# Weight streaming: how the low half of each float32r weight split is produced

A Trainium2 kernel in Tile, reviewed for correctness before it was run.

## The reference

~~~python
import math
import jax, jax.numpy as jnp
from jax import lax
import numpy as np
D_MODEL = 2048
BATCH = 1
SEQ = 512
DEPTH = 1
CHUNK = 64
CONV_WIDTH = D_MODEL
CONV_K = 3
SSM_WIDTH = D_MODEL // 2
SSM_GROUP = 16
SSM_GROUPS = SSM_WIDTH // SSM_GROUP
SSM_STATE = 64
DT_MIN = 0.001
DT_MAX = 0.1
RMS_EPS = 1e-6
_SIZES = (CONV_WIDTH, CONV_WIDTH, CONV_WIDTH, CONV_WIDTH,
          SSM_WIDTH, SSM_WIDTH,
          D_MODEL, D_MODEL)
N_IN = int(sum(_SIZES))
SPLITS = tuple(int(s) for s in np.cumsum(_SIZES)[:-1])
kernel_name = "hybrid_conv_s5_gated_encoder"
def rmsnorm(x, g):
    x32 = x.astype(jnp.float32)
    y = x32 * lax.rsqrt(jnp.mean(x32 * x32, axis=-1, keepdims=True) + RMS_EPS)
    return (y * g.astype(jnp.float32)).astype(x.dtype)
def causal_depthwise_conv(v, w):
    L = v.shape[1]
    vp = jnp.pad(v, ((0, 0), (CONV_K - 1, 0), (0, 0)))
    out = w[0] * vp[:, 0:L]
    for k in range(1, CONV_K):
        out = out + w[k] * vp[:, k:k + L]
    return out
def s5_scan(u, a_re, a_im, log_dt, b_re, b_im, c_re, c_im, d_skip):
    bsz, L, _ = u.shape
    f32 = jnp.float32
    ug = u.astype(f32).reshape(bsz, L, SSM_GROUPS, SSM_GROUP)
    lam = lax.complex(a_re.astype(f32), a_im.astype(f32))
    dt = jnp.exp(log_dt.astype(f32))[:, None]
    lam_bar = jnp.exp(lam * dt)
    b = lax.complex(b_re.astype(f32), b_im.astype(f32))
    b_bar = ((lam_bar - 1.0) / lam)[..., None] * b
    bu = jnp.einsum('gpc,blgc->blgp', b_bar, ug.astype(jnp.complex64))
    a = jnp.broadcast_to(lam_bar, bu.shape)
    def combine(e1, e2):
        a1, h1 = e1
        a2, h2 = e2
        return a1 * a2, a2 * h1 + h2
    _, h = lax.associative_scan(combine, (a, bu), axis=1)
    c = lax.complex(c_re.astype(f32), c_im.astype(f32))
    y = jnp.einsum('gcp,blgp->blgc', c, h).real + d_skip.astype(f32) * ug
    return y.reshape(bsz, L, SSM_WIDTH)
def hybrid_layer(x, norm_g, w_in, conv_w, w_out_a, a_re, a_im, log_dt, b_re, b_im,
                 c_re, c_im, d_skip, w_glu, b_glu, w_out_b, w_o):
    h = rmsnorm(x, norm_g)
    proj = jnp.einsum('bld,dn->bln', h, w_in)
    v, bg, cg, za, u, zb, ga, gb = jnp.split(proj, SPLITS, axis=-1)
    ya = bg * causal_depthwise_conv(cg * v, conv_w)
    ya = jnp.einsum('blc,cd->bld', ya * jax.nn.silu(za), w_out_a)
    yb = jax.nn.gelu(s5_scan(u, a_re, a_im, log_dt, b_re, b_im, c_re, c_im, d_skip))
    yb = yb * jax.nn.sigmoid(jnp.einsum('blc,ce->ble', yb, w_glu.astype(jnp.float32))
                             + b_glu.astype(jnp.float32))
    yb = yb.astype(x.dtype)
    yb = jnp.einsum('blc,cd->bld', yb * jax.nn.silu(zb), w_out_b)
    m = jax.nn.sigmoid(ga) * ya + jax.nn.sigmoid(gb) * yb
    return x + jnp.einsum('bld,de->ble', m, w_o)
def setup_inputs(seed: int = 0) -> dict:
    key = jax.random.key(seed)
    ks = jax.random.split(key, 20)
    f32 = jnp.float32
    n = lambda k, shape, s: jax.random.normal(k, shape, f32) * s
    res_scale = 1.0 / math.sqrt(2.0 * DEPTH)
    G, P, c = SSM_GROUPS, SSM_STATE, SSM_GROUP
    a_im_base = math.pi * jnp.arange(P, dtype=f32)
    return {
        "x": n(ks[0], (BATCH, SEQ, D_MODEL), 1.0),
        "norm_g": 1.0 + n(ks[1], (DEPTH, D_MODEL), 0.02),
        "w_in": n(ks[2], (DEPTH, D_MODEL, N_IN), D_MODEL ** -0.5),
        "conv_w": n(ks[3], (DEPTH, CONV_K, CONV_WIDTH), CONV_K ** -0.5),
        "w_out_a": n(ks[4], (DEPTH, CONV_WIDTH, D_MODEL), CONV_WIDTH ** -0.5),
        "a_re": -0.5 + n(ks[5], (DEPTH, G, P), 0.01),
        "a_im": a_im_base + n(ks[6], (DEPTH, G, P), 0.01),
        "log_dt": jax.random.uniform(ks[7], (DEPTH, G), f32,
                                     math.log(DT_MIN), math.log(DT_MAX)),
        "b_re": n(ks[8], (DEPTH, G, P, c), (2.0 * c) ** -0.5),
        "b_im": n(ks[9], (DEPTH, G, P, c), (2.0 * c) ** -0.5),
        "c_re": n(ks[10], (DEPTH, G, c, P), (2.0 * P) ** -0.5),
        "c_im": n(ks[11], (DEPTH, G, c, P), (2.0 * P) ** -0.5),
        "d_skip": n(ks[12], (DEPTH, G, c), 1.0),
        "w_glu": n(ks[13], (DEPTH, SSM_WIDTH, SSM_WIDTH), SSM_WIDTH ** -0.5),
        "b_glu": n(ks[14], (DEPTH, SSM_WIDTH), 0.02),
        "w_out_b": n(ks[15], (DEPTH, SSM_WIDTH, D_MODEL), SSM_WIDTH ** -0.5),
        "w_o": n(ks[16], (DEPTH, D_MODEL, D_MODEL), D_MODEL ** -0.5 * res_scale),
        "final_g": 1.0 + n(ks[17], (D_MODEL,), 0.02),
    }
def reference(x, norm_g, w_in, conv_w, w_out_a, a_re, a_im, log_dt, b_re, b_im,
              c_re, c_im, d_skip, w_glu, b_glu, w_out_b, w_o, final_g):
    for i in range(DEPTH):
        x = hybrid_layer(x, norm_g[i], w_in[i], conv_w[i], w_out_a[i], a_re[i], a_im[i],
                         log_dt[i], b_re[i], b_im[i], c_re[i], c_im[i], d_skip[i],
                         w_glu[i], b_glu[i], w_out_b[i], w_o[i])
    return rmsnorm(x, final_g)
_drawn_inputs = setup_inputs
def setup_inputs(seed=0):
    import zlib
    import numpy as np
    out = dict(_drawn_inputs(seed))
    spreads = {}
    factors = {'norm_g': 5.742,
     'a_re': 64.0,
     'a_im': 64.0,
     'log_dt': 64.0,
     'b_re': 64.0,
     'b_im': 64.0,
     'c_re': 64.0,
     'c_im': 64.0,
     'b_glu': 200.0,
     'final_g': 22.465,
     'd_skip': 4.719,
     'w_glu': 6.535,
     'w_out_b': 4.125}
    for name, (base, spread) in spreads.items():
        noise = np.random.default_rng([zlib.crc32(name.encode()), seed]).standard_normal(out[name].shape)
        drawn = base * np.exp(spread * noise) if base else spread * noise
        out[name] = __import__('jax').numpy.asarray(drawn.astype(out[name].dtype))
    for name, factor in factors.items():
        out[name] = (out[name] * factor).astype(out[name].dtype)
    return out
~~~

## The kernel before

This version passed the check below.

~~~python
from contextlib import ExitStack
import numpy as np
import concourse.bass as bass
import concourse.tile as tile
from concourse import mybir
from concourse._compat import with_exitstack
F32 = mybir.dt.float32
F32R = mybir.dt.float32r
I32 = mybir.dt.int32
AF = mybir.ActivationFunctionType
ALU = mybir.AluOpType
ADD, SUB, MUL = ALU.add, ALU.subtract, ALU.mult
P = 128
L = 512
D = 2048
KD = D // P
NG, NP, NC = 64, 64, 16
NQ = NG // 2
NB = 4
QB = NQ // NB
T = 4
NCH = L // T
SLOT = 1024
EPS = 1e-6
MAGIC = 12582912.0
RATE = 1.5
PRATE = 1.0
WARM = 9
class Ctx:
    pass
def _ew(nc):
    v = nc.vector
    def tt(o, a, b, op):
        return v.tensor_tensor(out=o, in0=a, in1=b, op=op)
    def ts(o, a, s1, op0, s2=None, op1=None):
        if op1 is None:
            return v.tensor_scalar(out=o, in0=a, scalar1=s1, scalar2=None, op0=op0)
        return v.tensor_scalar(out=o, in0=a, scalar1=s1, scalar2=s2, op0=op0, op1=op1)
    def stt(o, a, s, b, op0, op1):
        return v.scalar_tensor_tensor(out=o, in0=a, scalar=s, in1=b, op0=op0, op1=op1)
    return tt, ts, stt
def ssm_params(c, par, scratch):
    nc = c.nc
    tt, ts, stt = _ew(nc)
    W = 96
    a_t = c.r4.tile([P, 3, W], F32, tag="r4", name="ssm_par")
    keep = c.r4.tile([P, 14, 2, NQ], F32, tag="r4", name="ssm_keep")
    pw, ap, coef = keep[:, 0:5], keep[:, 5:13], keep[:, 13]
    nc.gpsimd.dma_start(a_t, par)
    views = []
    def new():
        if not views:
            blk = c.r4.tile([P, 10, W], F32, tag="r4", name="ssm_tmp")
            views.extend(blk[:, i, :] for i in range(9, -1, -1))
        return views.pop()
    are, aim, ldt = (a_t[:, i, :] for i in range(3))
    yield
    def exp(x):
        xc, n, t, y, r, z = new(), new(), new(), new(), new(), new()
        ts(xc, x, -150.0, ALU.max, 150.0, ALU.min)
        ts(n, xc, 1.44269504088896341, MUL, MAGIC, ADD)
        ts(n, n, MAGIC, SUB)
        stt(r, n, -0.693359375, xc, MUL, ADD)
        stt(r, n, 2.12194440e-4, r, MUL, ADD)
        yield
        tt(z, r, r, MUL)
        ts(y, r, 1.9875691500e-4, MUL)
        for co in (1.3981999507e-3, 8.3334519073e-3, 4.1665795894e-2, 1.6666665459e-1):
            stt(y, y, co, r, ADD, MUL)
        stt(y, y, 5.0000001201e-1, z, ADD, MUL)
        tt(y, y, r, ADD)
        ts(y, y, 1.0, ADD)
        yield
        for _ in range(2):
            ts(t, n, -127.0, ALU.max, 127.0, ALU.min)
            tt(n, n, t, SUB)
            e = t.bitcast(I32)
            ts(z, t, 127.0, ADD, 8388608.0, MUL)
            nc.vector.tensor_copy(e, z)
            tt(y, y, t, MUL)
        yield
        return y
    def sincos(x):
        n, r, z, t = new(), new(), new(), new()
        s, co, b0, b1 = new(), new(), new(), new()
        ts(n, x, 0.636619772367581343, MUL, MAGIC, ADD)
        ts(n, n, MAGIC, SUB)
        stt(r, n, -1.5703125, x, MUL, ADD)
        stt(r, n, -4.837512969970703125e-4, r, MUL, ADD)
        stt(r, n, -7.54978995489188216e-8, r, MUL, ADD)
        tt(z, r, r, MUL)
        yield
        ts(t, z, -1.9515295891e-4, MUL)
        stt(t, t, 8.3321608736e-3, z, ADD, MUL)
        stt(t, t, -1.6666654611e-1, z, ADD, MUL)
        tt(t, t, r, MUL)
        tt(s, t, r, ADD)
        ts(t, z, 2.443315711809948e-5, MUL)
        stt(t, t, -1.388731625493765e-3, z, ADD, MUL)
        stt(t, t, 4.166664568298827e-2, z, ADD, MUL)
        ts(t, t, -0.5, ADD)
        tt(t, t, z, MUL)
        ts(co, t, 1.0, ADD)
        yield
        ts(t, n, 0.25, MUL, -0.375, ADD)
        ts(t, t, MAGIC, ADD)
        ts(t, t, MAGIC, SUB)
        stt(n, t, -4.0, n, MUL, ADD)
        ts(b1, n, 0.5, MUL, -0.25, ADD)
        ts(b1, b1, MAGIC, ADD)
        ts(b1, b1, MAGIC, SUB)
        stt(b0, b1, -2.0, n, MUL, ADD)
        ts(b1, b1, -2.0, MUL, 1.0, ADD)
        yield
        ts(t, b0, -1.0, MUL, 1.0, ADD)
        sn, cs = r, z
        tt(n, s, b0, MUL)
        tt(sn, s, t, MUL)
        tt(cs, co, t, MUL)
        tt(co, co, b0, MUL)
        tt(sn, sn, co, ADD)
        tt(cs, cs, n, SUB)
        tt(sn, sn, b1, MUL)
        tt(cs, cs, b1, MUL)
        yield
        return sn, cs
    def cmul(o_re, o_im, ar, ai, br, bi, t):
        tt(o_re, ar, br, MUL)
        tt(t, ai, bi, MUL)
        tt(o_re, o_re, t, SUB)
        tt(o_im, ar, bi, MUL)
        tt(t, ai, br, MUL)
        tt(o_im, o_im, t, ADD)
    dt = yield from exp(ldt)
    lre, lim = new(), new()
    tt(lre, are, dt, MUL)
    tt(lim, aim, dt, MUL)
    er = yield from exp(lre)
    sn, cs = yield from sincos(lim)
    p1r, p1i, t = new(), new(), new()
    tt(p1r, er, cs, MUL)
    tt(p1i, er, sn, MUL)
    yield
    d, rc, nr, cfr, cfi = new(), new(), new(), new(), new()
    tt(d, are, are, MUL)
    tt(t, aim, aim, MUL)
    tt(d, d, t, ADD)
    nc.vector.reciprocal(out=rc, in_=d)
    tt(t, d, rc, MUL)
    ts(t, t, -1.0, MUL, 2.0, ADD)
    tt(rc, rc, t, MUL)
    ts(nr, p1r, 1.0, SUB)
    tt(cfr, nr, are, MUL)
    tt(t, p1i, aim, MUL)
    tt(cfr, cfr, t, ADD)
    tt(cfr, cfr, rc, MUL)
    tt(cfi, p1i, are, MUL)
    tt(t, nr, aim, MUL)
    tt(cfi, cfi, t, SUB)
    tt(cfi, cfi, rc, MUL)
    yield
    E = slice(0, NQ)
    nc.vector.memset(pw[:, 0, 0, :], 1.0)
    nc.vector.memset(pw[:, 0, 1, :], 0.0)
    nc.vector.tensor_copy(pw[:, 1, 0, :], p1r[:, E])
    nc.vector.tensor_copy(pw[:, 1, 1, :], p1i[:, E])
    t32 = t[:, E]
    for o, a, b in ((2, 1, 1), (3, 2, 1), (4, 2, 2)):
        cmul(pw[:, o, 0, :], pw[:, o, 1, :], pw[:, a, 0, :], pw[:, a, 1, :],
             pw[:, b, 0, :], pw[:, b, 1, :], t32)
        yield
    nc.vector.tensor_copy(coef[:, 0, :], cfr[:, E])
    nc.vector.tensor_copy(coef[:, 1, :], cfi[:, E])
    nc.vector.tensor_copy(ap[:, 0], pw[:, 4])
    for o, a, b in ((1, 0, 0), (2, 1, 0), (3, 1, 1), (4, 3, 0), (5, 3, 1), (6, 3, 2), (7, 3, 3)):
        cmul(ap[:, o, 0, :], ap[:, o, 1, :], ap[:, a, 0, :], ap[:, a, 1, :],
             ap[:, b, 0, :], ap[:, b, 1, :], t32)
        yield
    H = slice(0, NG)
    S = slice(NQ, W)
    wn = c.r4.tile([P, T, 2, NP], F32, tag="r4", name="ssm_wn")
    nc.vector.tensor_copy(wn[H, T - 1, 0, :], cfr[H, S])
    nc.vector.tensor_copy(wn[H, T - 1, 1, :], cfi[H, S])
    for s in range(T - 2, -1, -1):
        cmul(wn[H, s, 0, :], wn[H, s, 1, :], wn[H, s + 1, 0, :], wn[H, s + 1, 1, :],
             p1r[H, S], p1i[H, S], t[H, S])
        yield
    nc.gpsimd.dma_start(scratch, wn[H])
    c.pw, c.coef, c.ap = pw, coef, ap
    yield
class Block:
    def __init__(self, c, b, uy, scratch, bs_d, be_d, ce_d, d_d, msk):
        self.c, self.b, self.uy, self.scratch = c, b, uy, scratch
        self.bs_d, self.be_d, self.ce_d, self.d_d, self.msk = bs_d, be_d, ce_d, d_d, msk
        self.q0 = b * QB
        self.rows = slice(b * 32, (b + 1) * 32)
    def new(self, shape, name):
        t = self.c.r4.tile(shape, F32, tag="r4", name="ssm_" + name)
        return t
    def front(self):
        c, nc, b, q0, msk = self.c, self.c.nc, self.b, self.q0, self.msk
        tt, ts, stt = _ew(nc)
        u4 = self.u4 = self.new([P, QB, NCH], "u4")
        for s in range(T):
            nc.gpsimd.dma_start(u4[s * 32:(s + 1) * 32], self.uy[self.rows, :, s, :])
        wb = self.new([P, QB, 2, NP], "wb")
        sc = self.scratch.rearrange("(q g) s r p -> s g q (r p)", g=2)
        for s in range(T):
            for g2 in range(2):
                r0 = s * 32 + g2 * 16
                nc.gpsimd.dma_start(
                    wb[r0:r0 + 16].rearrange("c q r p -> c q (r p)"),
                    sc[s, g2, q0:q0 + QB, :].unsqueeze(0).to_broadcast([16, QB, 2 * NP]))
        bs = self.new([P, QB, 2, NP], "bs")
        nc.gpsimd.dma_start(bs, self.bs_d[b])
        smal = self.new([P, QB, 2, 2, NC], "bc")
        nc.gpsimd.dma_start(smal[:, :, 0], self.be_d[b])
        nc.gpsimd.dma_start(smal[:, :, 1], self.ce_d[b])
        yield
        self.F = []
        cr, ci = smal[:, :, 1, 0, :], smal[:, :, 1, 1, :]
        shp = [P, QB, NC]
        ft = self.new([P, QB, 5, NC], "ft")
        for ri in range(2):
            f = self.new([P, QB, 5, NC], "f")
            for tau in range(5):
                pr = c.pw[:, tau, 0, q0:q0 + QB].unsqueeze(2).to_broadcast(shp)
                pi = c.pw[:, tau, 1, q0:q0 + QB].unsqueeze(2).to_broadcast(shp)
                tt(ft[:, :, tau, :], ci, pi if ri == 0 else pr, MUL)
                tt(f[:, :, tau, :], cr, pr if ri == 0 else pi, MUL)
                if tau == 2:
                    yield
            if ri == 0:
                tt(f, f, ft, SUB)
            else:
                fl = f.rearrange("p q t c -> p (q t c)")
                stt(fl, fl, -1.0, ft.rearrange("p q t c -> p (q t c)"), MUL, SUB)
            self.F.append(f)
            yield
        br, bi = smal[:, :, 0, 0, :], smal[:, :, 0, 1, :]
        kr = c.coef[:, 0, q0:q0 + QB].unsqueeze(2).to_broadcast(shp)
        ki = c.coef[:, 1, q0:q0 + QB].unsqueeze(2).to_broadcast(shp)
        self.bb = bb = [self.new([P, QB, T, 2, NC], "bb") for _ in range(2)]
        bt = [ft[:, :, i, :] for i in range(4)]
        tt(bt[0], br, kr, MUL)
        tt(bt[1], bi, ki, MUL)
        tt(bt[2], br, ki, MUL)
        tt(bt[3], bi, kr, MUL)
        tt(bt[0], bt[0], bt[1], SUB)
        tt(bt[2], bt[2], bt[3], ADD)
        for ri in range(2):
            nc.gpsimd.memset(bb[ri], 0.0)
            for g2 in range(2):
                hp = slice(g2 * 64, (g2 + 1) * 64)
                nc.scalar.copy(bb[ri][hp, :, :, g2, :],
                               bt[2 * ri][hp].unsqueeze(2).to_broadcast([64, QB, T, NC]))
        yield
        self.sl = []
        tmp = self.new([P, QB, 2, NP], "t")
        for ri in range(2):
            if ri == 0:
                tt(tmp, wb, bs, MUL)
                tt(tmp[:, :, 0, :], tmp[:, :, 0, :], tmp[:, :, 1, :], SUB)
            else:
                tt(tmp[:, :, 0, :], wb[:, :, 0, :], bs[:, :, 1, :], MUL)
                tt(tmp[:, :, 1, :], wb[:, :, 1, :], bs[:, :, 0, :], MUL)
                tt(tmp[:, :, 0, :], tmp[:, :, 0, :], tmp[:, :, 1, :], ADD)
            yield
            m = self.new([P, QB, 2, NP], "sl")
            for g2 in range(2):
                nc.scalar.activation(m[:, :, g2, :], tmp[:, :, 0, :], AF.Copy, scale=msk[:, g2:g2 + 1])
            self.sl.append(m)
            yield
    def pe1(self):
        c, nc = self.c, self.c.nc
        self.hs = []
        for ri in range(2):
            h = self.new([P, QB, NCH], "h")
            for half in range(2):
                ps = c.psum()
                for i in range(4):
                    q = half * 4 + i
                    nc.tensor.matmul(ps[:, i * NCH:(i + 1) * NCH],
                                     self.sl[ri][:, q].rearrange("p g s -> p (g s)"),
                                     self.u4[:, q, :], start=True, stop=True)
                nc.scalar.copy(h[:, half * 4:half * 4 + 4, :].rearrange("p q k -> p (q k)"), ps)
                yield
            self.hs.append(h)
        kp = self.kp = c.psum()
        for q in range(QB):
            for ri in range(2):
                nc.tensor.matmul(kp[:, q * 64:(q + 1) * 64],
                                 self.bb[ri][:, q].rearrange("p t g c -> p (t g c)"),
                                 self.F[ri][:, q, 0:T].rearrange("p t c -> p (t c)"),
                                 start=ri == 0, stop=ri == 1)
        yield
    def post(self):
        c, nc, msk = self.c, self.c.nc, self.msk
        tt, ts, stt = _ew(nc)
        mi = self.mi = self.new([P, QB, T, 2, NC], "mi")
        nc.gpsimd.memset(mi, 0.0)
        kv = self.kp.rearrange("p (q t c) -> p q t c", t=T, c=NC)
        for s in range(T):
            hp = slice(s * 32, (s + 1) * 32)
            for g2 in range(2):
                ts(mi[hp, :, s:T, g2, :], kv[hp, :, 0:T - s, :], msk[hp, g2:g2 + 1], MUL)
            if s % 2:
                yield
        self.el = []
        for ri in range(2):
            e = self.new([P, QB, T, 2, NC], "el")
            nc.gpsimd.memset(e, 0.0)
            for g2 in range(2):
                hp = slice(g2 * 64, (g2 + 1) * 64)
                nc.scalar.copy(e[hp, :, :, g2, :], self.F[ri][hp, :, 1:5, :])
            self.el.append(e)
        yield
    def scan(self):
        c, nc, q0 = self.c, self.c.nc, self.q0
        tt, ts, stt = _ew(nc)
        NBK, BK = 16, 8
        hr, hi = (h.rearrange("p q (b i) -> p q b i", i=BK) for h in self.hs)
        tmp2 = self.new([P, 2, 4, QB * NBK], "t2")
        def apow(n, ri):
            return c.ap[:, n, ri, q0:q0 + QB]
        def step(k, n, dst, src, Ar, Ai):
            t = [tmp2[:, k % 2, j, 0:n] for j in range(4)]
            if n > QB:
                t = [v.rearrange("p (q b) -> p q b", q=QB) for v in t]
            (pr, pi), (dr, di) = src, dst
            tt(t[0], pr, Ar, MUL)
            tt(t[1], pi, Ai, MUL)
            tt(t[2], pr, Ai, MUL)
            tt(t[3], pi, Ar, MUL)
            tt(t[0], t[0], t[1], SUB)
            tt(t[2], t[2], t[3], ADD)
            tt(dr, dr, t[0], ADD)
            tt(di, di, t[2], ADD)
        shp = [P, QB, NBK]
        Ar, Ai = (apow(0, r).unsqueeze(2).to_broadcast(shp) for r in range(2))
        for i in range(1, BK):
            step(i, QB * NBK, (hr[:, :, :, i], hi[:, :, :, i]),
                 (hr[:, :, :, i - 1], hi[:, :, :, i - 1]), Ar, Ai)
            yield
        for k in range(1, NBK):
            step(k, QB, (hr[:, :, k, BK - 1], hi[:, :, k, BK - 1]),
                 (hr[:, :, k - 1, BK - 1], hi[:, :, k - 1, BK - 1]),
                 apow(BK - 1, 0), apow(BK - 1, 1))
            if k % 2 == 0:
                yield
        shp = [P, QB, NBK - 1]
        src = (hr[:, :, 0:NBK - 1, BK - 1], hi[:, :, 0:NBK - 1, BK - 1])
        for i in range(BK - 1):
            step(i, QB * (NBK - 1), (hr[:, :, 1:, i], hi[:, :, 1:, i]), src,
                 apow(i, 0).unsqueeze(2).to_broadcast(shp), apow(i, 1).unsqueeze(2).to_broadcast(shp))
            yield
    def pe2(self):
        c, nc, u4 = self.c, self.c.nc, self.u4
        tt, ts, stt = _ew(nc)
        ysb = self.new([P, QB, NCH], "y")
        for half in range(2):
            ps = c.psum()
            for i in range(4):
                q = half * 4 + i
                o = ps[:, i * NCH:(i + 1) * NCH]
                nc.tensor.matmul(o, self.mi[:, q].rearrange("p t g c -> p (t g c)"), u4[:, q, :],
                                 start=True, stop=False)
                for ri in range(2):
                    nc.tensor.matmul(o[:, 1:NCH], self.el[ri][:, q].rearrange("p t g c -> p (t g c)"),
                                     self.hs[ri][:, q, 0:NCH - 1], start=False, stop=ri == 1)
            for i in range(4):
                q = half * 4 + i
                stt(ysb[:, q, :], u4[:, q, :], self.d_d[:, self.q0 + q:self.q0 + q + 1],
                    ps[:, i * NCH:(i + 1) * NCH], MUL, ADD)
            yield
        for t_ in range(T):
            nc.gpsimd.dma_start(self.uy[self.rows, :, t_, :], ysb[t_ * 32:(t_ + 1) * 32])
        yield
def ssm_blocks(blocks):
    n = len(blocks)
    yield from blocks[0].front()
    for i, k in enumerate(blocks):
        yield from k.pe1()
        if i:
            yield from blocks[i - 1].pe2()
        yield from k.post()
        if i + 1 < n:
            yield from blocks[i + 1].front()
        yield from k.scan()
    for _ in range(4):
        yield
    yield from blocks[-1].pe2()
class WStream:
    def __init__(self, c, ahead):
        self.c, self.ahead = c, ahead
        self.todo, self.ready = [], []
    def add(self, src, resident=False):
        self.todo.append((src, resident))
    def load(self, first=None):
        if not self.todo:
            return
        c = self.c
        nc = c.nc
        src, resident = self.todo.pop(0)
        n = src.shape[1] * src.shape[2] if len(src.shape) == 3 else src.shape[1]
        flat = src.rearrange("p a b -> p (a b)") if len(src.shape) == 3 else src
        raw = c.wp.tile([P, SLOT], F32, tag="raw", bufs=2, name="w_raw")
        if resident:
            hi = c.r4.tile([P, SLOT], F32R, tag="r4", name="w_hi_r")
            lo = c.r4.tile([P, SLOT], F32R, tag="r4", name="w_lo_r")
        else:
            hi = c.wp.tile([P, SLOT], F32R, tag="hi", bufs=3, name="w_hi")
            lo = c.wp.tile([P, SLOT], F32R, tag="lo", bufs=3, name="w_lo")
        cuts = [0, 256, n] if first else [0, n]
        for a, b in zip(cuts, cuts[1:]):
            nc.sync.dma_start(raw[:, a:b], flat[:, a:b])
        if first:
            first()
        for a, b in zip(cuts, cuts[1:]):
            nc.scalar.copy(hi[:, a:b], raw[:, a:b])
            nc.vector.tensor_tensor(out=lo[:, a:b], in0=raw[:, a:b], in1=hi.bitcast(F32)[:, a:b], op=SUB)
        self.ready.append((hi, lo))
    def get(self):
        while len(self.ready) <= self.ahead and self.todo:
            self.load()
        return self.ready.pop(0)
@with_exitstack
def hybrid_kernel(ctx: ExitStack, tc: tile.TileContext, xT, x, cvec, fg, wu, wu7, wabc,
                  wgz, wgb, wga, wo, par, bs_d, be_d, ce_d, out):
    nc = tc.nc
    tt, ts, stt = _ew(nc)
    act = nc.scalar
    c = Ctx()
    c.nc = nc
    c.cst = ctx.enter_context(tc.tile_pool(name="cst", bufs=1))
    c.wp = ctx.enter_context(tc.tile_pool(name="wp", bufs=2))
    tp = ctx.enter_context(tc.tile_pool(name="tp", bufs=5))
    psp = ctx.enter_context(tc.tile_pool(name="ps", bufs=8, space=bass.MemoryType.PSUM))
    drp = ctx.enter_context(tc.tile_pool(name="dr", bufs=1, space=bass.MemoryType.DRAM))
    c.r4 = ctx.enter_context(tc.tile_pool(name="r4", bufs=36))
    uyp = tc.tile_pool(name="uyp", bufs=1)
    uyp_ctx = uyp.__enter__()
    def psum():
        t = psp.tile([P, L], F32, tag="ps", name="ps")
        return t
    c.psum = psum
    def tmp():
        t = tp.tile([P, L], F32, tag="tmp", name="tmp")
        return t
    def pair():
        t = c.r4.tile([P, 2, L], F32R, tag="r4", name="pair")
        return t
    def split(dst, src):
        act.copy(dst[:, 0], src)
        tt(dst[:, 1], src, dst[:, 0].bitcast(F32), SUB)
    W, W2 = WStream(c, 2), WStream(c, 0)
    for k in range(KD):
        W.add(wu[k])
    for h in range(2):
        W.add(wu7[h])
    for j in range(KD):
        for i in range(4):
            for h in range(2):
                W.add(wabc[j, i, h])
    for m in range(8):
        for h in range(2):
            W.add(wgz[m, 1 + h])
    for m in range(8):
        W.add(wgz[m, 0])
    for j in range(KD):
        for h in range(3):
            W.add(wgb[j, h])
    for j in range(KD):
        for h in range(4):
            W.add(wga[j, h])
    for n4 in range(4):
        for h in range(8):
            (W2 if n4 == 3 and h < 6 else W).add(wo[n4, h], resident=n4 == 3 and h < 6)
    cv_t = c.cst.tile([P, 106], F32, name="cvec_t")
    ng, cw = cv_t[:, 0:16], cv_t[:, 16:64].rearrange("p (k t) -> p k t", t=3)
    bgl, dsk, msk = cv_t[:, 64:72], cv_t[:, 72:104], cv_t[:, 104:106]
    nc.scalar.dma_start(cv_t, cvec)
    ones = c.cst.tile([P, P], F32, name="ones")
    nc.vector.memset(ones, 1.0)
    bgl0 = c.cst.tile([P, 1], F32, name="bgl0")
    nc.vector.memset(bgl0, 0.0)
    warm = c.cst.tile([P, 1], F32, name="warm")
    act.activation(warm, bgl0, AF.Tanh)
    wps = psum()
    for i in range(WARM):
        nc.tensor.matmul(wps[:, :P], ones, ones, start=True, stop=True)
    bgh = c.cst.tile([P, 8], F32, name="bgh")
    ts(bgh, bgl, 0.5, MUL)
    cvp = c.cst.tile([P, L + 2], F32, name="cvp")
    nc.vector.memset(cvp[:, 0:2], 0.0)
    scratch = drp.tile([NG, T, 2, NP], F32, name="ssm_scr")
    yag_d = [drp.tile([P, L], F32, name=f"yag{j}") for j in range(KD)]
    uy = uyp_ctx.tile([P, 8, T, NCH], F32, name="uy")
    bg = []
    owed = [0.0]
    def step(n=1.0):
        owed[0] += n
        while owed[0] >= 1.0:
            owed[0] -= 1.0
            while bg:
                try:
                    next(bg[0])
                    break
                except StopIteration:
                    bg.pop(0)
    def gemm(ps, acts, first=True, last=True, steps=0.0):
        hi, lo = W.get()
        hi, lo = (w.rearrange("p (k n) -> p k n", n=P) for w in (hi, lo))
        for k in range(8):
            a = acts[k]
            nc.tensor.matmul(ps, hi[:, k], a[:, 0], start=first and k == 0, stop=False)
            nc.tensor.matmul(ps, hi[:, k], a[:, 1], start=False, stop=False)
            nc.tensor.matmul(ps, lo[:, k], a[:, 0], start=False, stop=last and k == 7)
        step(steps)
    xs = []
    def load_x(k):
        if k % 2 == 0:
            xt = c.r4.tile([P, 2, L], F32, tag="r4", name="xt")
            xs.extend([xt[:, 0], xt[:, 1]])
        nc.sync.dma_start(xs[k], xT[:, k])
    ss = c.r4.tile([P, 2, L], F32, tag="r4", name="ss")
    rstd = ss[:, 1]
    ss = ss[:, 0]
    def square(k):
        if k == 0:
            act.activation(ss, xs[0], AF.Square)
        else:
            t = tmp()
            act.activation(t, xs[k], AF.Square)
            tt(ss, ss, t, ADD)
    hp = []
    def norm():
        ps = psum()
        nc.tensor.matmul(ps, ones, ss, start=True, stop=True)
        v, r, t = tmp(), tmp(), tmp()
        ts(v, ps, 1.0 / D, MUL, EPS, ADD)
        act.activation(t, v, AF.Sqrt)
        nc.vector.reciprocal(out=r, in_=t)
        yield
        tt(t, r, r, MUL)
        tt(t, t, v, MUL)
        ts(t, t, -0.5, MUL, 1.5, ADD)
        tt(rstd, r, t, MUL)
        yield
        for k in range(KD):
            t = tmp()
            stt(t, xs[k], ng[:, k:k + 1], rstd, MUL, MUL)
            h = pair()
            split(h, t)
            hp.append(h)
            yield
    pu = [psum() for _ in range(7)]
    bg.append(ssm_params(c, par, scratch))
    nrm = norm()
    xgs = []
    def scale_x(k):
        if k < KD:
            xg = pair()
            if k == 0:
                ts(xg[:, 0], xs[k], ng[:, k:k + 1], MUL)
            else:
                act.activation(xg[:, 0], xs[k], AF.Copy, scale=ng[:, k:k + 1])
            stt(xg[:, 1], xs[k], ng[:, k:k + 1], xg[:, 0].bitcast(F32), MUL, SUB)
            xgs.append(xg)
    load_x(0)
    W.load(first=lambda: scale_x(0))
    load_x(1)
    load_x(2)
    for k in range(KD):
        for i in range(2 * k + 3, min(2 * k + 5, KD)):
            load_x(i)
        xg = xgs.pop(0)
        hi, lo = W.get()
        for i in ((1, 2) if k == 0 else (k + 2,)):
            scale_x(i)
        for m in range(7):
            cs = slice(m * P, (m + 1) * P)
            nc.tensor.matmul(pu[m], hi[:, cs], xg[:, 0], start=k == 0, stop=False)
            nc.tensor.matmul(pu[m], hi[:, cs], xg[:, 1], start=False, stop=False)
            nc.tensor.matmul(pu[m], lo[:, cs], xg[:, 0], start=False, stop=k == KD - 1)
        for i in range(2 * k, min(2 * k + 2, KD)):
            square(i)
        if k >= 8:
            for _ in range(2):
                next(nrm, None)
        elif k >= 2:
            step(PRATE)
    for _ in nrm:
        pass
    for m in range(7):
        tt(uy[:, m], pu[m].rearrange("p (k s) -> p s k", s=T),
           rstd.rearrange("p (k s) -> p s k", s=T), MUL)
    ps = psum()
    gemm(ps, hp[:8], last=False)
    gemm(ps, hp[8:], first=False)
    act.copy(uy[:, 7], ps.rearrange("p (k s) -> p s k", s=T))
    yg = []
    def gelu(m):
        y = uy[:, m].rearrange("p s k -> p k s")
        t, u = tmp(), tmp()
        t3, u3 = (v.rearrange("p (k s) -> p k s", s=T) for v in (t, u))
        act.activation(t3, y, AF.Square)
        ts(t, t, 0.044715, MUL, 1.0, ADD)
        tt(t3, t3, y, MUL)
        yield
        act.activation(u, t, AF.Tanh, scale=0.7978845608028654)
        stt(t3, u3, 1.0, y, ADD, MUL)
        g = pair()
        split(g, t)
        yg.append(g)
        yield
    bg.append(ssm_blocks([Block(c, b, uy, scratch, bs_d, be_d, ce_d, dsk, msk) for b in range(NB)]))
    for m in range(8):
        bg.append(gelu(m))
    for j in range(KD):
        for i in range(4):
            ps = psum()
            gemm(ps, hp[:8], last=False, steps=RATE)
            gemm(ps, hp[8:], first=False, steps=RATE)
            if i == 0:
                cg = tmp()
                act.copy(cg, ps)
            elif i == 1:
                tt(cvp[:, 2:], ps, cg, MUL)
                cc = tmp()
                ts(cc, cvp[:, 0:L], cw[:, j, 0:1], MUL)
                stt(cc, cvp[:, 1:L + 1], cw[:, j, 1:2], cc, MUL, ADD)
                stt(cc, cvp[:, 2:L + 2], cw[:, j, 2:3], cc, MUL, ADD)
            elif i == 2:
                th = tmp()
                act.activation(th, ps, AF.Tanh, scale=0.5)
                stt(th, th, 1.0, ps, ADD, MUL)
                tt(cc, cc, th, MUL)
            else:
                ya = tmp()
                tt(ya, ps, cc, MUL)
                nc.gpsimd.dma_start(yag_d[j], ya)
    zb = []
    for m in range(8):
        ps = psum()
        gemm(ps, hp[:8], last=False, steps=RATE)
        gemm(ps, hp[8:], first=False, steps=RATE)
        if m % 2 == 0:
            zt = c.r4.tile([P, 2, L], F32, tag="r4", name="zb")
        tz = tmp()
        act.activation(tz, ps, AF.Tanh, scale=0.5)
        stt(zt[:, m % 2], tz, 1.0, ps, ADD, MUL)
        zb.append(zt[:, m % 2])
    while bg:
        step()
    yb = []
    for m in range(8):
        ps = psum()
        gemm(ps, yg)
        th, g = tmp(), tmp()
        act.activation(th, ps, AF.Tanh, scale=0.25, bias=bgh[:, m:m + 1])
        tt(g, yg[m][:, 0].bitcast(F32), yg[m][:, 1].bitcast(F32), ADD)
        stt(g, th, 1.0, g, ADD, MUL)
        tt(g, g, zb[m], MUL)
        b = pair()
        split(b, g)
        yb.append(b)
    uyp.__exit__(None, None, None)
    r4b = ctx.enter_context(tc.tile_pool(name="r4b", bufs=4))
    yap = []
    yraw = []
    def fetch():
        if len(yraw) < KD:
            t = tmp()
            nc.gpsimd.dma_start(t, yag_d[len(yraw)])
            yraw.append(t)
    def reload():
        k = len(yap)
        fetch()
        t = yraw[k]
        if k < 4:
            p = r4b.tile([P, 2, L], F32R, tag="r4", name="pair_b")
        else:
            p = pair()
        split(p, t)
        yap.append(p)
    tb = []
    for j in range(KD):
        ps = psum()
        gemm(ps, hp[:8], last=False)
        gemm(ps, hp[8:], first=False)
        th = tmp()
        act.activation(th, ps, AF.Tanh, scale=0.5)
        ps = psum()
        gemm(ps, yb)
        if j % 2 == 0:
            tbt = c.r4.tile([P, 2, L], F32, tag="r4", name="tb")
        stt(tbt[:, j % 2], th, 1.0, ps, ADD, MUL)
        tb.append(tbt[:, j % 2])
        if j == 7:
            fetch()
        elif j >= 8:
            reload()
    for j in range(KD):
        ps = psum()
        gemm(ps, hp[:8], last=False)
        gemm(ps, hp[8:], first=False)
        th = tmp()
        act.activation(th, ps, AF.Tanh, scale=0.5)
        while len(yap) < KD:
            reload()
        ps = psum()
        gemm(ps, yap[:8], last=False)
        gemm(ps, yap[8:], first=False)
        stt(th, th, 1.0, ps, ADD, MUL)
        stt(tb[j], tb[j], 0.25, th, MUL, ADD)
    mp = []
    for k in range(KD):
        p = pair()
        split(p, tb[k])
        mp.append(p)
    fgt = [r4b.tile([P, 1024], F32, tag="r4", name="fg") for _ in range(2)]
    for i in range(2):
        nc.gpsimd.dma_start(fgt[i], fg[:, i * 1024:(i + 1) * 1024].to_broadcast([P, 1024]))
    ot = []
    for t in range(4):
        for i in range(2):
            o = c.r4.tile([P, 1024], F32, tag="r4", name="o")
            nc.gpsimd.dma_start(o, x[t * P:(t + 1) * P, i * 1024:(i + 1) * 1024])
            ot.append(o)
    def omm(ps, t, w, kk, first, last, c0=0, c1=L):
        hi, lo = (v.rearrange("p (k n) -> p k n", n=L) for v in w)
        for k2 in range(2):
            a = mp[kk * 2 + k2]
            cs = slice(t * P, (t + 1) * P)
            nc.tensor.matmul(ps, a[:, 0, cs], hi[:, k2, c0:c1], start=first and k2 == 0, stop=False)
            nc.tensor.matmul(ps, a[:, 0, cs], lo[:, k2, c0:c1], start=False, stop=False)
            nc.tensor.matmul(ps, a[:, 1, cs], hi[:, k2, c0:c1], start=False, stop=last and k2 == 1)
    st = c.cst.tile([P, 4, 8], F32, name="st")
    def chunk(t, n4, a=0, b=L):
        return ot[t * 2 + n4 // 2][:, (n4 % 2) * L + a:(n4 % 2) * L + b]
    def gain(n4, a=0, b=L):
        return fgt[n4 // 2][:, (n4 % 2) * L + a:(n4 % 2) * L + b]
    def evac(ps, t, n4, i, a=0, b=L):
        o = chunk(t, n4, a, b)
        stt(o, ps, 0.25, o, MUL, ADD)
        sq = tmp()
        act.activation(sq[:, :b - a], o, AF.Square, accum_out=st[:, t, i:i + 1])
    def add_up(t, i, scale, bias):
        v = st[:, t, 5:6]
        tt(v, st[:, t, 0:1], st[:, t, 1:2], ADD)
        for n in range(2, i):
            tt(v, v, st[:, t, n:n + 1], ADD)
        ts(v, v, scale, MUL, bias, ADD)
    for n4 in range(3):
        pss = [psum() for _ in range(4)]
        for kk in range(8):
            w = W.get()
            for t in range(4):
                omm(pss[t], t, w, kk, kk == 0, kk == 7)
            if n4 == 1 and kk >= 4 or n4 == 2 and kk % 3 == 1:
                W2.load()
        for t in range(4):
            evac(pss[t], t, n4, n4)
    wl = []
    for t in range(4):
        parts = [(0, L)] if t < 3 else [(0, L // 2), (L // 2, L)]
        for n, (a, b) in enumerate(parts):
            ps = psum()[:, :b - a]
            for kk in range(8):
                if t == 0:
                    wl.append(W2.get() if kk < 6 else W.get())
                omm(ps, t, wl[kk], kk, kk == 0, kk == 7, a, b)
            if n == len(parts) - 1:
                add_up(t, 3 + n, 1.0 / D, EPS)
                for i in range(3):
                    tt(chunk(t, i), chunk(t, i), gain(i), MUL)
                if a:
                    tt(chunk(t, 3, 0, a), chunk(t, 3, 0, a), gain(3, 0, a), MUL)
            evac(ps, t, 3, 3 + n, a, b)
        last = st[:, t, 2 + len(parts):3 + len(parts)]
        v, r, s = (st[:, t, i:i + 1] for i in (5, 6, 7))
        stt(v, last, 1.0 / D, v, MUL, ADD)
        act.activation(s, v, AF.Sqrt)
        nc.vector.reciprocal(out=r, in_=s)
        stt(s, r, r, v, MUL, MUL)
        ts(s, s, -0.5, MUL, 1.5, ADD)
        tt(r, r, s, MUL)
        rows = out[t * P:(t + 1) * P]
        act.activation(chunk(t, 2), chunk(t, 2), AF.Copy, scale=r)
        for i in range(2):
            ts(chunk(t, i), chunk(t, i), r, MUL)
            nc.sync.dma_start(rows[:, i * L:(i + 1) * L], chunk(t, i))
        nc.scalar.dma_start(rows[:, 2 * L:3 * L], chunk(t, 2))
        stt(chunk(t, 3, a, b), chunk(t, 3, a, b), r, gain(3, a, b), MUL, MUL)
        if a:
            ts(chunk(t, 3, 0, a), chunk(t, 3, 0, a), r, MUL)
        nc.sync.dma_start(rows[:, 3 * L:], chunk(t, 3))
def _layout(inp):
    f = np.ascontiguousarray
    g = {k: np.asarray(v, dtype=np.float32) for k, v in inp.items()}
    x = g["x"].reshape(L, D)
    w_in = g["w_in"][0]
    uch = np.array([i4 * 256 + m * 32 + r for m in range(8) for i4 in range(4) for r in range(32)])
    def halves(w):
        K, N = w.shape
        return w.reshape(K // 1024, 8, P, N // P, P).transpose(3, 0, 2, 1, 4)
    v, bg, cg, za, u, zb, ga, gb = np.split(w_in, [2048, 4096, 6144, 8192, 9216, 10240, 12288], axis=1)
    u, zb = u[:, uch], zb[:, uch]
    wu = u.reshape(KD, P, 1024)[:, :, :896]
    wu7 = halves(u[:, 896:])[0]
    wabc = np.stack([halves(w) for w in (cg, v, za, bg)], axis=1)
    wgz = np.concatenate([halves(g["w_glu"][0][uch][:, uch]), halves(zb)], axis=1)
    wgb = np.concatenate([halves(gb), halves(g["w_out_b"][0][uch])], axis=1)
    wga = np.concatenate([halves(ga), halves(g["w_out_a"][0])], axis=1)
    wo = g["w_o"][0].reshape(8, 2, P, 4, L).transpose(3, 0, 2, 1, 4)
    xT = x.T.reshape(KD, P, L).transpose(1, 0, 2)
    def states(a):
        return a.reshape(NQ, 2, NP).transpose(1, 2, 0).reshape(P, NQ)
    ldt = np.broadcast_to(g["log_dt"][0][:, None], (NG, NP))
    par = np.stack([np.concatenate([states(a), np.concatenate([a, a], 0)], 1)
                    for a in (g["a_re"][0], g["a_im"][0], ldt)], 1)
    b6 = np.stack([g["b_re"][0], g["b_im"][0]], 0).reshape(2, NB, QB, 2, NP, NC)
    bs = np.broadcast_to(b6.transpose(1, 3, 5, 2, 0, 4)[:, None],
                         (NB, T, 2, NC, QB, 2, NP)).reshape(NB, P, QB, 2, NP)
    be = b6.transpose(1, 3, 4, 2, 0, 5).reshape(NB, P, QB, 2, NC)
    c6 = np.stack([g["c_re"][0], g["c_im"][0]], 0).reshape(2, NB, QB, 2, NC, NP)
    ce = c6.transpose(1, 3, 5, 2, 0, 4).reshape(NB, P, QB, 2, NC)
    cvec = np.zeros((P, 106), np.float32)
    cvec[:, 0:16] = g["norm_g"][0].reshape(KD, P).T
    cvec[:, 16:64] = g["conv_w"][0].reshape(3, KD, P).transpose(2, 1, 0).reshape(P, 48)
    cvec[:, 64:72] = g["b_glu"][0][uch].reshape(8, P).T
    cvec[:, 72:104] = np.tile(g["d_skip"][0].reshape(NQ, 2, NC).transpose(1, 2, 0).reshape(32, NQ), (T, 1))
    for r in range(P):
        cvec[r, 104 + (r // NC) % 2] = 1.0
    return {
        "xT": f(xT), "x": f(x), "cvec": cvec, "fg": f(g["final_g"].reshape(1, D)),
        "wu": f(wu), "wu7": f(wu7), "wabc": f(wabc), "wgz": f(wgz), "wgb": f(wgb),
        "wga": f(wga), "wo": f(wo), "par": f(par), "bs": f(bs), "be": f(be), "ce": f(ce),
    }
_INS = ["xT", "x", "cvec", "fg", "wu", "wu7", "wabc", "wgz", "wgb", "wga", "wo",
        "par", "bs", "be", "ce"]
def kernel(**inputs):
    import concourse.bacc as _bacc
    from concourse.bass_utils import run_bass_kernel_spmd as _run
    nc = _bacc.Bacc("TRN2", target_bir_lowering=False, num_devices=1)
    lay = _layout(inputs)
    arrays, args = {}, []
    for name in _INS:
        a = lay[name]
        arrays[f"in_{name}_dram"] = a
        args.append(nc.dram_tensor(f"in_{name}_dram", a.shape, mybir.dt.from_np(a.dtype),
                                   kind="ExternalInput").ap())
    args.append(nc.dram_tensor("out_0_dram", (L, D), F32, kind="ExternalOutput").ap())
    with tile.TileContext(nc) as tc:
        hybrid_kernel(tc, *args)
    r = _run(nc, [arrays], core_ids=[0])
    return np.asarray(r.results[0]["out_0_dram"]).reshape(1, L, D)
~~~

## The change

Each weight slot is split into a rounded float32r half `hi` and a remainder `lo`, so that three fast matmuls give nearly fp32 accuracy. The change takes the remainder off the Vector engine for streamed slots. The Scalar engine writes `-hi` into `lo`, and an accumulating DMA from the GpSimd queue adds the original weights from DRAM, leaving `raw - hi`. The latency-critical first slot and the resident slots of the last projection keep the Vector subtraction.

~~~diff
--- before.py
+++ after.py
@@ -417,9 +417,13 @@
         if first:
             first()
         for a, b in zip(cuts, cuts[1:]):
             nc.scalar.copy(hi[:, a:b], raw[:, a:b])
-            nc.vector.tensor_tensor(out=lo[:, a:b], in0=raw[:, a:b], in1=hi.bitcast(F32)[:, a:b], op=SUB)
+            if first or resident:
+                nc.vector.tensor_tensor(out=lo[:, a:b], in0=raw[:, a:b], in1=hi.bitcast(F32)[:, a:b], op=SUB)
+            else:
+                nc.scalar.mul(lo[:, a:b], hi.bitcast(F32)[:, a:b], -1.0)
+                nc.gpsimd.dma_start(lo[:, a:b], flat[:, a:b], accum_op=ADD)
         self.ready.append((hi, lo))
     def get(self):
         while len(self.ready) <= self.ahead and self.todo:
             self.load()
~~~

## The check

The check is the build for the chip, then a run in the instruction-level simulator with its race detector on. The run must end, and the outputs must be finite and agree with the reference within bounds. The ways it can end:

A. it passes
B. a data race: two accesses to the same memory (SBUF, PSUM or DRAM) that nothing orders, a PSUM bank conflict among them
C. a semaphore race: a wait that different increments can meet, or an increment or clear that is not ordered with a wait and can change what the wait sees
D. deadlock or hang: instructions wait on each other for ever, whether the build finds the cycle, the simulator stops, or the run times out
E. NaN or inf turns up in an output or on the way
F. wrong values: finite, but they differ from the reference by more than the check allows
G. a read of memory that was never written or still holds another tile's data, or an access out of bounds
H. the build refuses the kernel: no space, an operand or instruction that the hardware rules do not allow, or a check of the builder such as low-precision accumulation
I. the chip stops the program with an error

## The review, before the run

Only `WStream.load` changes. Slots with `first` or `resident` set behave as before. The new path covers 307 of the 308 slots on `W`: `wu` 16 (less the first), `wu7` 2, `wabc` 128, `wgz` 24, `wgb` 48, `wga` 64 and `wo` 26.

**Dtype and legality of the accumulating DMA (least trusted place).** `nc.gpsimd.dma_start(lo[:, a:b], flat[:, a:b], accum_op=ADD)` reads float32 and writes float32r, so one transfer both casts and accumulates. The Trainium skill's "DMA: Bandwidth & Descriptors" allows each feature only on the GpSimd queue and says a float32r destination always casts. The queue is right for both. That page does not forbid the combination, but it does not show it either. A builder rule against casting while accumulating, or against accumulating in float32r, would refuse the kernel here.

**Order of cast and add.** `hi` is `raw` rounded to float32r, and `-hi` is exactly representable, so the multiply by -1.0 loses nothing. If the add runs in fp32 and the result is rounded on the write, `-hi + raw` is exact before rounding. `lo` then has the same value as the old subtraction.

If the source were rounded before the add, the sum would be `-hi + hi = 0`. The `lo` matmuls would contribute nothing and every streamed weight would keep only float32r precision. The author's three-product split suggests the bound would notice. Rounding on the write is the natural reading, so this remains a smaller risk.

**Ordering on `lo`.** ACT writes `-hi`, the DMA reads and rewrites the same bytes, and then PE reads them. These are tracked accesses to one tile. The DMA waits for ACT, and the matmuls wait for DMA completion. The next tenant's first write is an ACT multiply, which waits for the old tile's accessors. Nothing else touches the bytes between the DMA's read and its write.

**DRAM side.** `flat` is an external input that the sync DMA and the GpSimd DMA both only read. No write can race with it.

**Slots.** `raw` has 2 buffers, and `hi` and `lo` have 3 each. `get` fills `ready` to three and pops one. The fourth load therefore comes after the first slot's matmuls in program order. The order of first writes within each tag is unchanged, and `lo` merely gets its first write from ACT. `raw` now has one reader instead of two, so it frees sooner. The last two streamed slots held in `wl` fit, because `W.todo` is then empty.

**Pool queue.** The added DMAs share an in-order queue with the SSM loads, `memset`s and `yag_d` stores. An accumulating DMA may hold those up while it waits for ACT, and ACT may wait for PE to free `lo`. PE's earlier matmuls do not depend on later Pool work, because the engine streams come from one schedule. This costs time but forms no cycle.

**Shapes and coverage.** The non-first path has one cut, `[0, n]`. For `wu`, n is 896, and the loop reads seven blocks of 128 columns, exactly 896. All other slots are 1024 wide and fully written. `flat` is the same contiguous view the sync DMA uses. Every destination element is named once, and each partition row is 4 KiB or less.

**Uninitialised reads.** The accumulate reads `lo`, but the multiply has already written the same `[:, a:b]`, so no NaN enters.

**PSUM and semaphores.** No PSUM access or matmul flag changes. All semaphores are generated by the framework, and no manual waits are added.

**Operands.** `hi.bitcast(F32)` as an ACT input reads initialised 4-byte words, and the float32r output matches the existing `nc.scalar.copy(hi, raw)`. The final producer of `lo` also writes float32r, so the matmul still receives an operand written in its own dtype.

The weights now cross the DMA engines twice, which affects speed only.

Chances: A 0.51, B 0.03, C 0.01, D 0.04, E 0.01, F 0.14, G 0.02, H 0.22, I 0.02.

Forecast: A

## The result

The version passed the check. It also gave the right result on a Trainium2 chip.

## An earlier try

An earlier version of this change deadlocked:

~~~text
DeadlockException: Deadlock detected!
Tile fg_11669 (needed by I-11671, InstDMACopy from kernel.py::728) is waiting for a slot of tag 'r4' of pool 'r4b' (bufs=4); all of that tag's slots are held by pair_b_8776, pair_b_8879, pair_b_8983, pair_b_9086.
Tile pair_9600 (needed by I-9601, InstTensorCopy from kernel.py::458) is waiting for a slot of tag 'r4' of pool 'r4' (bufs=34); all of that tag's slots are held by pair_591, pair_596, pair_632, pair_637, pair_673, pair_678, pair_714, pair_719, pair_755, pair_760, pair_793, pair_798, pair_831, pair_836, pair_841, pair_846, pair_9190, pair_9293, pair_9397, pair_9500, pair_9570, pair_9575, pair_9580, pair_9585, pair_9590, pair_9595, tb_7982, tb_8179, tb_8376, tb_8573, tb_8772, tb_8979, tb_9186, tb_9393.
Tile tmp_9994 (needed by I-9995, InstActivation from kernel.py::713) is waiting for a slot of tag 'tmp' (without tag= or offset=, a tile's tag is its name) of pool 'tp' (bufs=5); all of that tag's slots are held by tmp_9566, tmp_9593, tmp_9598, tmp_9734, tmp_9864.
[cut]
~~~

From that version to this one:

~~~diff
--- before.py
+++ after.py
@@ -409,8 +409,8 @@
             hi = c.r4.tile([P, SLOT], F32R, tag="r4", name="w_hi_r")
             lo = c.r4.tile([P, SLOT], F32R, tag="r4", name="w_lo_r")
         else:
-            hi = c.wp.tile([P, SLOT], F32R, tag="hi", bufs=4, name="w_hi")
-            lo = c.wp.tile([P, SLOT], F32R, tag="lo", bufs=4, name="w_lo")
+            hi = c.wp.tile([P, SLOT], F32R, tag="hi", bufs=3, name="w_hi")
+            lo = c.wp.tile([P, SLOT], F32R, tag="lo", bufs=3, name="w_lo")
         cuts = [0, 256, n] if first else [0, n]
         for a, b in zip(cuts, cuts[1:]):
             nc.sync.dma_start(raw[:, a:b], flat[:, a:b])
@@ -441,7 +441,7 @@
     tp = ctx.enter_context(tc.tile_pool(name="tp", bufs=5))
     psp = ctx.enter_context(tc.tile_pool(name="ps", bufs=8, space=bass.MemoryType.PSUM))
     drp = ctx.enter_context(tc.tile_pool(name="dr", bufs=1, space=bass.MemoryType.DRAM))
-    c.r4 = ctx.enter_context(tc.tile_pool(name="r4", bufs=34))
+    c.r4 = ctx.enter_context(tc.tile_pool(name="r4", bufs=36))
     uyp = tc.tile_pool(name="uyp", bufs=1)
     uyp_ctx = uyp.__enter__()
     def psum():
@@ -457,7 +457,7 @@
     def split(dst, src):
         act.copy(dst[:, 0], src)
         tt(dst[:, 1], src, dst[:, 0].bitcast(F32), SUB)
-    W, W2 = WStream(c, 3), WStream(c, 0)
+    W, W2 = WStream(c, 2), WStream(c, 0)
     for k in range(KD):
         W.add(wu[k])
     for h in range(2):
~~~

## Why

**Ordering on `lo`.** Three engines touch each streamed `lo` slot. The Scalar engine writes it with `nc.scalar.mul(lo[:, a:b], hi.bitcast(F32)[:, a:b], -1.0)`. The GpSimd-queue DMA then reads and rewrites it with `accum_op=ADD`, and the Tensor engine reads it in `gemm`, `omm` or the `pu` loop. All three name the same tile, so Tile generates the waits.

This matters more than for a plain copy. The DMA page of the Trainium skill says nothing holds the bytes between an accumulate's read and its write. A second unordered writer could lose data. Here there is none: the two statements cover the same `[:, a:b]`, and the next tenant's first write is another `mul` that waits for the old tile's accessors. Writing fewer columns in `mul` than the DMA accumulates would have made the DMA read bytes that the new tile had not written.

**Queue and dtype.** The same page ties accumulate and cast to the GpSimd queue, and `nc.gpsimd.dma_start` is that queue. Issuing it from `nc.sync`, beside the `raw` load, would break that rule. The pass shows that a float32 source accumulated into a float32r destination is accepted.

**Numbers.** Negating `hi` is exact, so `-hi + raw` is the old remainder if rounding comes after the add. Rounding the source first, in the same way as the copy into `hi`, would give `-hi + hi = 0` and leave only float32r weights. The pass, and the right result on the chip, fit rounding after the add. No bitwise comparison of `lo` is shown. Whether the bounds would catch an all-zero `lo` was not run.

**Weight slots.** `get` loads while `len(self.ready) <= self.ahead`. With `W = WStream(c, 2)` it fills three and pops one, which matches `bufs=3`. With `ahead` at 3 and three buffers, a fourth tile would be wanted before the first slot's matmuls are in the code (not run).

**The `r4` pool.** The earlier try decides this point. It carried the same two-line remainder, but had `bufs=34` for `r4` and four `hi` and `lo` buffers.

Its waiter is `pair_9600`. Its 34 holders are 16 `hp` pairs, 10 `yap` pairs and 8 `tb` tiles. `yap[0..3]` sit in `r4b` as the four `pair_b`. `yap[4..7]` come from `reload` at j = 12 to 15 of the `wgb` loop. The other eight come from `while len(yap) < KD: reload()` at j = 0 of the `wga` loop. With 10 held, `pair_9600` is `yap[14]`.

In code order every holder was written before the waiter, and every holder's last use comes after it. `hp` and `yap` are read in each `wga` trip up to j = 15, and `tb` is read by `split(p, tb[k])` after that loop. The `gemm(ps, yap[8:], first=False)` of j = 0 and of each later trip needs `yap[14]`, and the weight slots it reads are not freed until it runs. The `fg` wait follows: its holders are the `pair_b`, also read until j = 15.

The demand is therefore 16 + 12 + 8 = 36, exactly the present `bufs=36`. The output stage needs the same number: 16 `mp`, 8 `o` and 12 resident weight tiles. At `bufs=35` the count predicts a deadlock (not run).

The move from 34 to 36 costs two 4 KiB slots per partition, which is what dropping one `hi` and one `lo` buffer returns. Three edits were made together, so no run isolates the pool size. The message and the count both point to it.

## On a chip

A simulator pass alone leaves open whether the silicon's accumulating DMA rounds to float32r after the add, and whether the read-modify-write is free of interference; the skill's DMA page documents lost writes when nothing orders such accesses. The stated chip run gave the right result, which shows a right output for that run; it does not by itself show where the rounding falls.

## The review in hindsight

The forecast was right. The step that decided it was "The DMA waits for ACT, and the matmuls wait for DMA completion", together with the exactness of `-hi` and the match of the `[:, a:b]` ranges. The dtype question was rightly named as the least trusted place, and the 0.22 on a build refusal was a fair price with no line to close it.

One count was left out. "Slots" counts `raw`, `hi` and `lo` but never the `r4` pool, although `load` also draws from it for resident slots. The diff leaves `r4` alone and the version before it passed, so the conclusion holds. Counting `hp`, `yap` and `tb` at j = 0 of the `wga` loop gives 36 of 36. That shows how little room any rebalancing of buffers had.

## What to carry to other kernels

When an accumulating DMA replaces a compute subtraction, check four things: the seed covers exactly the DMA's range, the seed, the DMA, the reader and any other access to those bytes are ordered (under Tile, by naming the same tile), the queue is GpSimd, and rounding falls after the add. When buffers move from one pool to another, count the donor pool's live tiles at its peak, including the tiles whose last use lies after the waiting allocation. Here the peak was exactly 36, and 34 deadlocked at build.
